# A change to a kernel

A Trainium2 kernel in raw Bass. Each change is traced through the code before it is run; then its result is given, and at the end why.

## The inputs

From the reference program:

~~~python
D_MODEL = 1024
BATCH = 1
SEQ = 512
DEPTH = 2
CHUNK = 64
HEAD_DIM = 64
NORM_EPS = 1e-6
D_FF = 2816
A_HEADS = 4
A_LEFT_CHUNKS = 8
A_REL_PAST = 128
A_REL_SIZE = CHUNK + A_REL_PAST
B_HEADS = 4
B_CONV = 4
C_Q_HEADS = 8
C_KV_HEADS = 2
C_WINDOW = 128
C_WINDOW_CHUNKS = C_WINDOW // CHUNK
ROPE_THETA = 10000.0
N_BRANCH = 3
N_ADA = 9
A_W = A_HEADS * HEAD_DIM
B_W = B_HEADS * HEAD_DIM
C_QW = C_Q_HEADS * HEAD_DIM
C_KVW = C_KV_HEADS * HEAD_DIM
IN_SIZES = (A_W, A_W, A_W, 3 * B_W, B_W, B_HEADS, B_HEADS, C_QW, C_KVW, C_KVW, N_BRANCH * D_MODEL)
IN_TOTAL = 3 * A_W + 4 * B_W + 2 * B_HEADS + C_QW + 2 * C_KVW + N_BRANCH * D_MODEL
F32 = jnp.float32
kernel_name = 'hybrid_chunk_causal_encoder_block'
_drawn_inputs = setup_inputs
def setup_inputs(seed: int = 0) -> dict:
    key = jax.random.key(seed)
    ks = jax.random.split(key, 24)
    def nrm(k, shape, scale):
        return jax.random.normal(k, shape, jnp.float32) * scale
    def gain(k, shape):
        return 1.0 + 0.05 * jax.random.normal(k, shape, jnp.float32)
    dt = jnp.exp(jax.random.uniform(ks[12], (DEPTH, B_HEADS), jnp.float32, math.log(1e-3), math.log(1e-1)))
    return {
        'x': nrm(ks[0], (BATCH, SEQ, D_MODEL), 1.0),
        'c': nrm(ks[1], (BATCH, D_MODEL), 1.0),
        'ada_w': nrm(ks[2], (DEPTH, D_MODEL, N_ADA * D_MODEL), 0.5 * D_MODEL ** -0.5),
        'ada_b': nrm(ks[3], (DEPTH, N_ADA * D_MODEL), 0.1),
        'ffn1_norm_g': gain(ks[4], (DEPTH, D_MODEL)),
        'ffn1_w_in': nrm(ks[5], (DEPTH, D_MODEL, 2 * D_FF), D_MODEL ** -0.5),
        'ffn1_w_out': nrm(ks[6], (DEPTH, D_FF, D_MODEL), D_FF ** -0.5),
        'mix_norm_g': gain(ks[7], (DEPTH, D_MODEL)),
        'mix_w_in': nrm(ks[8], (DEPTH, D_MODEL, IN_TOTAL), D_MODEL ** -0.5),
        'a_rel_bias': nrm(ks[9], (DEPTH, A_HEADS, A_REL_SIZE), 0.5),
        'b_conv_w': nrm(ks[10], (DEPTH, B_CONV, 3 * B_W), B_CONV ** -0.5),
        'b_a_log': jnp.log(jax.random.uniform(ks[11], (DEPTH, B_HEADS), jnp.float32, 1.0, 16.0)),
        'b_dt_bias': dt + jnp.log(-jnp.expm1(-dt)),
        'b_norm_g': gain(ks[13], (DEPTH, HEAD_DIM)),
        'c_sinks': nrm(ks[14], (DEPTH, C_Q_HEADS), 1.0),
        'w_up_a': nrm(ks[15], (DEPTH, A_W, D_MODEL), A_W ** -0.5),
        'w_up_b': nrm(ks[16], (DEPTH, B_W, D_MODEL), B_W ** -0.5),
        'w_up_c': nrm(ks[17], (DEPTH, C_QW, D_MODEL), C_QW ** -0.5),
        'mix_w_out': nrm(ks[18], (DEPTH, D_MODEL, D_MODEL), D_MODEL ** -0.5),
        'ffn2_norm_g': gain(ks[19], (DEPTH, D_MODEL)),
        'ffn2_w_in': nrm(ks[20], (DEPTH, D_MODEL, 2 * D_FF), D_MODEL ** -0.5),
        'ffn2_w_out': nrm(ks[21], (DEPTH, D_FF, D_MODEL), D_FF ** -0.5),
        'final_norm_g': gain(ks[22], (D_MODEL,)),
    }
def setup_inputs(seed=0):
    import zlib
    import numpy as np
    out = dict(_drawn_inputs(seed))
    spreads = {}
    factors = {'ffn1_norm_g': 5.019,
     'mix_norm_g': 3.318,
     'a_rel_bias': 3.478,
     'b_norm_g': 6.765,
     'c_sinks': 46.651,
     'ffn2_norm_g': 5.062}
    for name, (base, spread) in spreads.items():
        noise = np.random.default_rng([zlib.crc32(name.encode()), seed]).standard_normal(out[name].shape)
        drawn = base * np.exp(spread * noise) if base else spread * noise
        out[name] = jnp.asarray(drawn.astype(out[name].dtype))
    for name, factor in factors.items():
        out[name] = (out[name] * factor).astype(out[name].dtype)
    return out
~~~

## The kernel

This version passes the check below. Parts that the changes do not touch are left out, as marked.

~~~python
from contextlib import ExitStack
import numpy as np
import concourse.bass as bass
from concourse import mybir
F32 = mybir.dt.float32
F32R = mybir.dt.float32r
ALU = mybir.AluOpType
ACT = mybir.ActivationFunctionType
AX = mybir.AxisListType
P = 128
D_MODEL, SEQ, DEPTH = 1024, 512, 2
CHUNK, HEAD = 64, 64
D_FF = 2816
EPS = 1e-6
KD = D_MODEL // P
# ... lines 16 to 18 left out
KMAX = max(F_HALF)
ADA_FIRST, ADA_LAYER, ADA_MAIN = 16, 72, 56
ADA_LOTS = KD
RAW = 4
UNITS = 180
LAG = 3
SUB = 60
MIX = SUB
# ... lines 27 to 42 left out
    def __init__(self, sem, per_layer, credit=0):
        self.sem, self.per_layer, self.credit = sem, per_layer, credit
    def at(self, layer, n):
        return layer * self.per_layer + (n + self.credit)
def encoder_kernel(nc, a, out):
    ctx = ExitStack()
    with ctx:
        base = [16512]
        def place(name, shape, dt, at=None):
            size = 4 * int(np.prod(shape[1:]))
            size = (size + 31) // 32 * 32
            off = base[0] if at is None else at
            if at is None:
                base[0] += size
            return nc.alloc_sbuf_tensor_at(name, shape, dt, offset=off)
        A0 = base[0]
        base[0] += 65536
        x = place("x", [P, KD, SEQ], F32)
        uh = place("uh", [P, KD, SEQ], F32R)
        ul = place("ul", [P, KD, SEQ], F32R)
        RAW0 = base[0]
        raw = place("raw", [P, RAW, KMAX * P], F32)
        WH0 = base[0]
        wh = place("wh", [P, 2, KMAX * P], F32R)
        wl = place("wl", [P, 2, KMAX * P], F32R)
# ... lines 68 to 77 left out
        ident = place("ident", [P, P], F32)
# ... lines 79 to 87 left out
        cos = place("cos", [P, SEQ], F32)
        sin = place("sin", [P, SEQ], F32)
# ... lines 90 to 103 left out
        ab_T = place("ab_T", [8, SEQ], F32)
        warm = place("warm", [P, 2], F32)
        gate_hold = place("gate_hold", [P, SEQ], F32)
        ssq = place("ssq", [P, SEQ], F32)
        sq = place("sq", [P, 2, SEQ], F32)
        h32 = place("h32", [P, 2, SEQ], F32, A0 + 57344)
        silu_s = place("silu_s", [P, 2, SEQ], F32, A0 + 61440)
        hh = place("hh", [P, KMAX, SEQ], F32R, A0)
        hl = place("hl", [P, KMAX, SEQ], F32R, A0 + KMAX * 2048)
        t_buf = place("t_buf", [P, 4, SEQ], F32, A0 + 49152)
        ada0 = place("ada0", [P, 16, KD * P], F32, A0)
        oh = place("oh", [P, KD, SEQ], F32R, A0)
        ol = place("ol", [P, KD, SEQ], F32R, A0 + 16384)
        W0 = A0 + 32768
        bp = place("bp", [P, 8, SEQ], F32, W0)
# ... lines 119 to 121 left out
        wT = place("wT", [P, 2, SEQ], F32, A0)
# ... lines 123 to 127 left out
        Ym = place("Ym", [P, 8, CHUNK], F32, A0 + 30720)
        cT = place("cT", [P, 8, CHUNK], F32, A0 + 20480)
        eg = place("eg", [P, 2, 2, P], F32, A0 + 22528)
        pc = place("pc", [P, 6, SEQ], F32, W0)
# ... lines 132 to 137 stand in the diff
        sco = place("sco", [P, 8, 2 * P], F32, W0 + 16384)
        pT = place("pT", [P, TT, SEQ], F32, W0 + 24576)
        up_m = place("up_m", [P, 5, SEQ], F32, W0 + 12288)
        assert base[0] <= 229368, base[0]
        PS = ctx.enter_context(nc.psum_tensor("PS", [P, 8, SEQ], F32))
        gates_dram = nc.dram_tensor("gates_dram", (24, P, SEQ), F32, kind="Internal").ap()
        def sig(name, per_layer=0, credit=0):
            return Signal(ctx.enter_context(nc.semaphore(name)), per_layer, credit)
        arrived = [sig(f"arrived{j}", 16 * UNITS // RAW) for j in range(RAW)]
# ... lines 147 to 152 stand in the diff
        cond_done = sig("cond_done")
        layer_in = sig("layer_in", 16 * 5)
        x_in = sig("x_in")
        ada0_in = [sig(f"ada0_in{j}") for j in range(ADA_LOTS)]
# ... lines 157 to 168 left out
        uh_done = sig("uh_done", 24)
        ul_done = sig("ul_done", 24)
        silu_done = sig("silu_done", 44, 2)
# ... lines 172 to 177 left out
        in_done = sig("in_done", 44, 4)
# ... lines 179 to 261 left out
        def _(e):
# ... lines 263 to 275 left out
            def load(l, m, j, src, K):
                n = l * UNITS + (4 * m + j + 1)
                e.wait_ge(hi_ready.sem, n)
                e.wait_ge(lo_ready.sem, n)
                e.dma_start(raw[:, j, 0:K * P], src).then_inc(arrived[j].sem, 16)
            for l in range(DEPTH):
                def ffn(first, name):
                    m0 = first // RAW
                    for half, F in enumerate(F_HALF):
# ... lines 285 to 287 left out
                        m0 += F // 2
                        with e.Fori(0, 2) as i:
                            for j in range(4):
                                load(l, m0 + i, j, a[f"{name}_out{half}"][l * 8 + 4 * i + j], F)
# ... lines 292 to 299 left out
                with e.Fori(0, 11) as i:
                    for j in range(4):
                        load(l, MIX // RAW + i, j, a["mix_in"][l * 44 + 4 * i + j], KD)
                with e.Fori(0, 2) as i:
                    for j in range(4):
                        load(l, U_UP // RAW + i, j, a["mix_up"][l * 8 + 4 * i + j], KD)
                with e.Fori(0, 2) as i:
                    for j in range(4):
                        load(l, U_OUT // RAW + i, j, a["mix_out"][l * 8 + 4 * i + j], KD)
                ffn(2 * SUB, "ffn2")
# ... lines 310 to 315 left out
        def _(e):
# ... lines 317 to 323 left out
            for t, src in ((tri, "tri"), (same_chunk, "same_chunk"), (tri_c, "tri_c"), (later_c, "later_c"),
                           (ident_c, "ident_c"), (rot, "rot"), (cos, "cos"),
                           (sin, "sin"), (c_mask, "c_mask"), (a_mask, "a_mask")):
                e.dma_start(t[:, :], a[src]).then_inc(tables_in.sem, 16)
            e.dma_start(level_mask[:, :, :], a["level_mask"]).then_inc(tables_in.sem, 16)
# ... lines 329 to 331 left out
            for l in range(DEPTH):
                with e.Fori(0, ADA_MAIN // 2) as i:
                    for j in range(2):
                        load_unit(l, i, j, l * ADA_LAYER + 2 * i + (ADA_FIRST + j))
                with e.Fori(ADA_MAIN // 2, ADA_LAYER // 2) as i:
# ... lines 337 to 339 left out
        def _(e):
            e.wait_ge(consts_in.sem, 16 * 6)
            def unit(l, n, j, K, bank, xh, xl, waits=None, ks=None):
                ks = range(K) if ks is None else ks
                if ks[0] == 0:
                    e.wait_ge(lo_ready.sem, n + (1 + RAW))
                for k in ks:
                    if waits is not None:
                        waits(k)
                    for w, v in ((wh, xh), (wh, xl), (wl, xh)):
                        mm = e.matmul(PS[:, bank, :], w[:, j % 2, k * P:(k + 1) * P], v[:, k, :],
                                      start=(k == 0 and w is wh and v is xh), stop=(k == K - 1 and w is wl))
                if ks[-1] == K - 1:
                    mm.then_inc(unit_done.sem, 1)
            def first_pair(l, n, banks, s):
                for step in range(KD + LAG):
                    for j, k in ((0, step), (1, step - LAG)):
                        if not 0 <= k < KD:
                            continue
                        if k == 0:
                            e.wait_ge(lo_ready.sem, n + (j + 1 + RAW))
                        if j == 0:
                            e.wait_ge(uh_done.sem, uh_done.at(l, 8 * s + k + 1))
                        for w, v in ((wh, uh), (wl, uh), (wh, ul)):
                            if j == 0 and v is ul:
                                e.wait_ge(ul_done.sem, ul_done.at(l, 8 * s + k + 1))
                            mm = e.matmul(PS[:, banks[j], :], w[:, j, k * P:(k + 1) * P], v[:, k, :],
# ... lines 367 to 372 stand in the diff
                e.wait_ge(ssq_done.sem, ssq_done.at(l, 6 * (s + 1)))
                for t in range(TT):
                    e.matmul(PS[:, 6, t:t + 1], ssq[:, t * P:(t + 1) * P], ones_mean[:, 0:1],
                             start=t == 0, stop=False)
# ... lines 377 to 379 left out
                                  start=False, stop=t == TT - 1)
                mm.then_inc(norm_mm.sem, 1)
                e.wait_ge(rstd_done.sem, rstd_done.at(l, s + 1))
                for t in range(TT):
# ... lines 384 to 389 stand in the diff
                for half, F in enumerate(F_HALF):
                    def in_unit(i, j):
                        n = l * UNITS + 4 * i + (n0 + j)
                        f = l * 44 + 2 * i + (base_f + F_HALF[0] * half + j // 2)
                        e.wait_ge((h_done if j % 2 else silu_done).sem, f + 1)
# ... lines 395 to 402 stand in the diff
                            in_unit(i, j)
                    n0 += 2 * F
                    fs = base_f + (F_HALF[0] if half == 0 else 22)
                    with e.Fori(0, 2) as i:
                        for j in range(4):
                            n = l * UNITS + 4 * i + (n0 + j)
                            e.wait_ge(x_done.sem, l * 40 + 4 * i + (out_index(l, s, half, j) + 1))
                            def h_there(k):
                                if k >= F - 2:
                                    e.wait_ge(hl_done.sem, hl_done.at(l, fs - (F - 1 - k)))
                            unit(l, n, j, F, 4 + j % 2, hh, hl, h_there if j == 0 else None)
                    n0 += 8
            def mixing(l):
                def proj(m):
                    e.wait_ge(in_done.sem, l * 44 + (m + 1))
                    unit(l, l * UNITS + (MIX + m), m, KD, m % 4, uh, ul)
                at_quarter = [0]
                def gates(quarters):
                    for _ in range(quarters):
                        g, part = divmod(at_quarter[0], 4)
                        at_quarter[0] += 1
                        m = gate_unit(g)
                        if part == 0:
                            if g in (18, 23):
                                e.wait_ge(bias_done.sem, bias_done.at(l, TT if g == 18 else 2 * TT))
                            else:
                                e.wait_ge(in_done.sem, in_done.at(l, m if g >= 17 else m - 1))
                        unit(l, l * UNITS + (MIX + m), m, KD, gate_bank(g), uh, ul,
                             ks=range(2 * part, 2 * part + 2))
                def proj_a(i, ks=range(KD)):
                    if ks[0] == 0:
# ... lines 434 to 441 stand in the diff
                    for v, w in ((uh, ab_hi), (ul, ab_hi), (uh, ab_lo)):
                        mm = e.matmul(PS[0:8, 6, :], w[:, k, :], v[:, k, :],
                                      start=(k == 0 and v is uh and w is ab_hi), stop=(k == KD - 1 and w is ab_lo))
                mm.then_inc(ab_mm.sem, 1)
                for i in range(4):
                    proj(9 + i)
                    if i == 0:
                        e.wait_ge(tables_in.sem, 16 * 11)
                        e.wait_ge(ab_copied.sem, ab_copied.at(l, 1))
                        for t in range(TT):
                            mm = e.transpose(PS[:, 6, 8 * t:8 * t + 8], ab_T[:, t * P:(t + 1) * P], ident[0:8, 0:8])
# ... lines 453 to 465 left out
                e.wait_ge(in_done.sem, in_done.at(l, 14))
                e.wait_ge(ab_a.sem, ab_a.at(l, 5))
                e.wait_ge(ab_v.sem, ab_v.at(l, 5))
                halves = (slice(0, 64), slice(64, 128))
# ... lines 470 to 514 left out
                def by_token(t):
                    if t % 2:
                        e.wait_ge(tok_done.sem, tok_done.at(l, t))
                    elif t:
# ... lines 519 to 647 left out
                e.wait_ge(in_done.sem, in_done.at(l, M_A))
                scores_c(0)
                proj_a(0)
                for t in range(TT):
# ... lines 652 to 669 left out
                    for z, kt in enumerate(kts):
# ... lines 671 to 674 left out
                        for h in range(8):
                            mm = e.transpose(PS[:, 4 + h // 4, (h % 4) * P:(h % 4 + 1) * P],
                                             sco[:, h, kt * P:(kt + 1) * P], ident[:, :])
# ... lines 678 to 690 left out
                def scores_a(t):
                    for h in range(4):
                        r = slice(64 * (h % 2), 64 * (h % 2) + 64)
# ... lines 694 to 697 left out
                e.wait_ge(in_done.sem, in_done.at(l, gate_unit(19)))
                scores_a(0)
                for y in range(2):
                    for t in range(TT):
                        mm = e.transpose(PS[:, 4 + y, t * P:(t + 1) * P], pc[:, 4 + y, t * P:(t + 1) * P], ident[:, :])
                mm.then_inc(vt_mm.sem, 1)
                for t in range(TT):
# ... lines 705 to 712 left out
                    for kt in range(t + 1):
                        e.wait_ge(pt_done.sem, pt_done.at(l, n_pt + max(kt - 1, 0)))
                        for h in range(4):
                            sh = sco[:, 2 * h:2 * h + 2, :].rearrange("p a n -> p (a n)")
                            mm = e.transpose(PS[:, 4 + kt % 2, h * P:(h + 1) * P], sh[:, kt * P:(kt + 1) * P], ident[:, :])
# ... lines 718 to 721 left out
                    for two in range(2):
                        for kt in range(t + 1):
                            for h in (2 * two, 2 * two + 1):
                                r = slice(64 * (h % 2), 64 * (h % 2) + 64)
# ... lines 726 to 729 left out
                for d in range(KD):
                    n = l * UNITS + (U_UP + d)
                    e.wait_ge(mg_used.sem, l * 8 + (d + 1))
                    e.wait_ge(lo_ready.sem, n + (1 + RAW))
                    for b, ks in ((2, range(4, 8)), (1, range(2, 4)), (0, range(0, 2))):
                        if d == 0 and b == 0:
                            e.wait_ge(o_lo.sem, o_lo.at(l, 8))
                            e.wait_ge(in_done.sem, in_done.at(l, M_IN))
                        for k in ks:
                            for w, v in ((wh, oh), (wh, ol), (wl, oh)):
                                mm = e.matmul(PS[:, 3 * (d % 2) + b, :], w[:, d % 2, k * P:(k + 1) * P], v[:, k, :],
                                              start=(k == ks[0] and w is wh and v is oh),
                                              stop=(k == ks[-1] and w is wl))
                        mm.then_inc((up_part if b else unit_done).sem, 1)
                with e.Fori(0, 2) as i:
                    for j in range(4):
                        n = l * UNITS + 4 * i + (U_OUT + j)
# ... lines 747 to 749 left out
                        unit(l, n, j, KD, 6 + j % 2, uh, ul, m_there if j == 0 else None)
            for l in range(DEPTH):
                norm(l, 0)
                ffn(l, 0, 0)
                norm(l, 1)
                mixing(l)
# ... lines 756 to 767 stand in the diff
                        split(l, m0 + 1, i, j - 2, K)
# ... lines 769 to 779 stand in the diff
            def split(l, m0, i, j, K):
# ... lines 781 to 802 stand in the diff
                    e.activation(uh[:, k, :], t_buf[:, k % 4, :], ACT.Identity, bias=mod[:, k:k + 1])\
                        .then_inc(uh_done.sem, 1)
            def ffn(l, s, first, last):
                base_f = 22 * (s // 2)
                for half, F in enumerate(F_HALF):
                    f0 = base_f + F_HALF[0] * half
                    def use_in(i, j):
                        multiplied(l, first + j, i)
                        f = l * 44 + 2 * i + (f0 + j // 2)
                        if j % 2 == 0:
                            e.wait_ge(h_done.sem, f + 1)
                            e.activation(silu_s[:, j // 2, :], PS[:, j // 2, :], ACT.Silu).then_inc(silu_done.sem, 1)
                        else:
# ... lines 816 to 822 stand in the diff
                            d = 4 * i + j
                            if d == 1:
# ... lines 825 to 837 stand in the diff
                    e.activation(dst, PS[:, bank, :], ACT.Copy).then_inc(in_done.sem, 1)
                def project_a(i):
                    multiplied(l, MIX + M_A + i)
                    e.activation(pc[:, i, :], PS[:, 7, :], ACT.Copy).then_inc(in_done.sem, 1)
                    ahead(MIX + M_A + i)
                def gate_step(g):
                    m = gate_unit(g)
                    if g < 17:
                        ahead(MIX + m)
                    multiplied(l, MIX + m)
# ... lines 848 to 850 left out
                    e.activation(hold[:, :], PS[:, gate_bank(g), :], ACT.Copy).then_inc(in_done.sem, 1)
                    if g >= 17:
                        ahead(MIX + m)
                    e.wait_ge(in_done.sem, in_done.at(l, m + 1))
# ... lines 855 to 899 left out
                for q in range(PAIRS):
                    for lv in range(LEVELS):
                        g = LEVELS * q + lv
                        if lv >= 1:
                            e.wait_ge(y_mm.sem, y_mm.at(l, g + 1))
                            e.activation(Ym[:, :, :], PS[:, 5, :].rearrange("p (s n) -> p s n", s=8), ACT.Copy)\
                                .then_inc(y_done.sem, 1)
                        if GATE_AT[g] is not None:
# ... lines 908 to 911 left out
                    e.activation(u_val[:, 2 * q:2 * q + 2, :, :].rearrange("p t s n -> p (t s n)"), PS[:, 5, :], ACT.Copy)
                    for c in range(2):
                        by_chunk = wT[:, :, 2 * P * q:2 * P * (q + 1)].rearrange("p a (t c n) -> p c t a n", t=2, c=2)
                        last = e.activation(by_chunk[:, c, :, :, :], PS[:, 6 + c, 0:4 * CHUNK]
                                            .rearrange("p (t a n) -> p t a n", t=2, a=2), ACT.Copy)
                    last.then_inc(uw_done.sem, 1)
# ... lines 918 to 920 left out
                for c in range(2):
                    by_chunk = bp[:, 4:6, :].rearrange("p a n -> p (a n)").rearrange("p (u c n) -> p c u n", c=2, n=CHUNK)
                    last = e.activation(by_chunk[:, c, :, :], PS[:, 6 + c, :].rearrange("p (u n) -> p u n", n=CHUNK), ACT.Copy)
                last.then_inc(o_done.sem, 1)
# ... lines 925 to 934 left out
                def normalised_hi(i):
                    e.wait_ge(on_step.sem, on_step.at(l, 3 * (i + 1)))
                    e.activation(oh[:, 2 + i, :], bp[:, 4 + i, :], ACT.Copy).then_inc(ob_hi.sem, 1)
                def probs_T(n, banks, dst):
                    e.wait_ge(pt_mm.sem, pt_mm.at(l, n + 1))
                    e.activation(dst, banks, ACT.Copy).then_inc(pt_done.sem, 1)
                n = 0
                for t in range(TT):
# ... lines 943 to 962 left out
                    if t == 0:
                        normalised_hi(1)
                        e.wait_ge(vt_mm.sem, vt_mm.at(l, 1))
                        e.activation(v_tok[:, :, 0:P], PS[:, 6, :].rearrange("p (t n) -> p t n", t=TT), ACT.Copy)\
# ... lines 967 to 972 left out
                    e.activation(oh[:, 4:8, t * P:(t + 1) * P], PS[:, 6, :].rearrange("p (a n) -> p a n", a=4),
                                 ACT.Copy).then_inc(o_hi.sem, 1)
# ... lines 975 to 981 left out
                e.activation(v_tok[:, :, :].rearrange("p t (y n) -> p y t n", y=2),
                             PS[:, 4:6, :].rearrange("p y (t n) -> p y t n", t=TT), ACT.Copy).then_inc(vt_done.sem, 1)
                for t in range(TT):
                    w = (t + 1) * P
                    e.wait_ge(negmax_done.sem, negmax_done.at(l, 4 + t + 1))
                    for h in range(4):
                        sh = sco[:, 2 * h:2 * h + 2, :].rearrange("p a n -> p (a n)")
                        last = e.activation(sh[:, 0:w], sh[:, 0:w], ACT.Exp, bias=mx[:, 16 + h:17 + h],
                                            accum_out=mx[:, 32 + h:33 + h])
                    last.then_inc(exp_done.sem, 1)
# ... lines 992 to 1000 left out
                    e.activation(oh[:, 0:2, t * P:(t + 1) * P], PS[:, 6, 0:256].rearrange("p (a n) -> p a n", a=2),
                                 ACT.Copy).then_inc(o_hi.sem, 1)
                def sigmoids(d):
                    e.wait_ge(gate_back[d % 2].sem, gate_back[d % 2].at(l, 48 * (d // 2 + 1)))
                    for b in range(3):
                        last = e.activation(g_in[d % 2][b][:, :], g_in[d % 2][b][:, :], ACT.Sigmoid)
                    last.then_inc(sig_done.sem, 1)
# ... lines 1008 to 1010 left out
                for d in range(KD):
# ... lines 1012 to 1016 left out
                        sigmoids(d + 1)
                    e.wait_ge(merge_step.sem, merge_step.at(l, 2 * (d + 1)))
                    e.activation(uh[:, d, :], up_m[:, 3 + d % 2, :], ACT.Copy).then_inc(mh_done.sem, 1)
# ... lines 1020 to 1025 stand in the diff
                    square(l, 1, d)
            e.wait_ge(cond_in.sem, 16)
            e.activation(cond[:, :], cond[:, :], ACT.Silu).then_inc(cond_done.sem, 1)
            e.sem_inc(hi_ready.sem, RAW)
# ... lines 1030 to 1033 left out
            for l in range(DEPTH):
                norm(l, 0, 0)
                ffn(l, 0, 0, False)
                norm(l, 1, SUB)
                mixing(l)
                norm(l, 2, 2 * SUB)
                ffn(l, 2, 2 * SUB, True)
            root(DEPTH, 0)
        @block.vector
        def _(e):
            TTo, TS, STT = e.tensor_tensor, e.tensor_scalar, e.scalar_tensor_tensor
            def split(l, m0, i, j, K):
# ... lines 1046 to 1051 stand in the diff
                if d == 0 or d == KD - 1:
                    return
                e.wait_ge(sq_done.sem, sq_done.at(l, 8 * (s + 1) + d + 1))
                if d >= 2:
                    e.wait_ge(ssq_done.sem, ssq_done.at(l, 6 * (s + 1) + d - 1))
                TTo(ssq[:, :], ssq[:, :], sq[:, d % 2, :], ALU.add).then_inc(ssq_done.sem, 1)
            def inverse_root(l, s):
                e.wait_ge(root_done.sem, root_done.at(l, s + 1))
                e.reciprocal(rstd_tok[:, :], root_tok[:, :]).then_inc(rstd_done.sem, 1)
            def norm(l, s, n):
                e.wait_ge(ada_step.sem, ada_step.at(l, (0, 32, 56)[s]))
                q, v = bass.ds(l * 3 + s, 1), bass.ds(l * 72 + 24 * s, 16)
                TTo(mod[:, :], ada_sum[:, v], ada_b[:, v], ALU.add).then_inc(mod_done.sem, 1)
                e.wait_ge(mod_done.sem, mod_done.at(l, s + 1))
                STT(out=scale_eff[:, :], in0=mod[:, 8:16], scalar=1.0,
# ... lines 1067 to 1076 stand in the diff
                        e.wait_ge(ul_done.sem, ul_done.at(l, 8 * s + k - 3))
                    STT(out=t_buf[:, k % 4, :], in0=x[:, k, :], scalar=scale_eff[:, k:k + 1], in1=PS[:, 6, :],
                        op0=ALU.mult, op1=ALU.mult).then_inc(t_done.sem, 1)
                scaled(0)
                scaled(1)
                for k in range(KD):
                    e.wait_ge(uh_done.sem, uh_done.at(l, 8 * s + k + 1))
                    STT(out=ul[:, k, :], in0=t_buf[:, k % 4, :], scalar=mod[:, k:k + 1], in1=uh[:, k, :],
                        op0=ALU.add, op1=ALU.subtract).then_inc(ul_done.sem, 1)
# ... lines 1086 to 1103 left out
            def residual(l, s, half, d, bank):
                STT(out=x[:, d, :], in0=PS[:, bank, :], scalar=gate_eff[:, d:d + 1], in1=x[:, d, :],
                    op0=ALU.mult, op1=ALU.add).then_inc(x_done.sem, 1)
            def ffn(l, s, first, last):
                base_f = 22 * (s // 2)
                for half, F in enumerate(F_HALF):
                    f0 = base_f + F_HALF[0] * half
                    def use_in(i, j):
# ... lines 1112 to 1114 left out
                        multiplied(l, first + j, i)
                        e.wait_ge(silu_done.sem, f + 3)
# ... lines 1117 to 1120 left out
                        TTo(hl[:, slot, :].rearrange("p a n -> p (a n)"), h32[:, j // 2, :],
                            hh[:, slot, :].rearrange("p a n -> p (a n)"), ALU.subtract).then_inc(hl_done.sem, 1)
                        if s == 0:
                            for b in range(2):
# ... lines 1125 to 1131 stand in the diff
                    def use_out(i, j):
                        multiplied(l, first + j, i)
                        residual(l, s, half, 4 * i + j, 4 + j % 2)
                        if half == 1:
                            add_square(l, s, 4 * i + j)
                        if s == 0 and (half == 0 or i == 0):
# ... lines 1138 to 1148 stand in the diff
                        .then_inc(ab_v.sem, 1)
                    e.wait_ge(ab_v.sem, ab_v.at(l, 3))
                    STT(out=by_t(0), in0=by_t(192), scalar=-1.0,
                        in1=sc[:, 224:228].unsqueeze(1).broadcast_to([P, TT, 4]), op0=ALU.mult, op1=ALU.mult)\
                        .then_inc(ab_v.sem, 1)
                e.wait_ge(ab_hi_done.sem, ab_hi_done.at(l, 1))
                e.wait_ge(tables_in.sem, 16 * 11)
                TTo(ab_lo[:, :, :], ab_raw[:, :, :], ab_hi[:, :, :], ALU.subtract).then_inc(ab_lo_done.sem, 1)
                by_t = lambda c: sc[:, c:c + 16].rearrange("p (t s) -> p t s", t=TT)
                for m in range(14):
# ... lines 1159 to 1165 left out
                    if m == 13:
# ... lines 1167 to 1170 left out
                        TTo(sc[:, 208:224], sc[:, 144:160], sc[:, 128:144], ALU.subtract).then_inc(ab_v.sem, 1)
                    ahead(MIX + m)
                    if m < 6:
                        e.wait_ge(in_done.sem, in_done.at(l, m + 1))
# ... lines 1175 to 1178 left out
                        for back in (1, 2, 3):
                            e.wait_ge(conv_step.sem, conv_step.at(l, 3 * m + back))
                            STT(out=y[:, back:], in0=v[:, :SEQ - back], scalar=conv_w[:, m, 3 - back:4 - back],
# ... lines 1182 to 1205 left out
                def differences(q):
                    e.wait_ge(gcb_mm.sem, gcb_mm.at(l, q + 1))
                    TTo(lT[q][:, :, :], ps8(4 if q else 5), sc[:, 128 + 8 * q:136 + 8 * q].unsqueeze(2)
                        .broadcast_to([P, 8, CHUNK]), ALU.subtract).then_inc(diff_done.sem, 1)
                def products(q, x2, dst):
                    for par in range(2):
                        last = TTo(dst[:, :, 2 * par:2 * par + 2, :],
                                   PS[:, 2 + par, 256 * x2:256 * x2 + 256].rearrange("p (t a n) -> p t a n", t=2, a=2),
                                   tiles(dcy)[:, :, 2 * par:2 * par + 2, :], ALU.mult)
                    last.then_inc(mask_step.sem, 1)
# ... lines 1216 to 1238 left out
                def rope(i):
                    e.wait_ge(rot_mm.sem, rot_mm.at(l, i + 1))
                    TTo(sq[:, i % 2, :], PS[:, 2 + i // 4, :], sin[:, :], ALU.mult).then_inc(rot_step.sem, 1)
                    TTo(ct[i][:, :], ct[i][:, :], cos[:, :], ALU.mult).then_inc(rot_step.sem, 1)
# ... lines 1243 to 1248 left out
                for q in range(PAIRS):
# ... lines 1250 to 1261 left out
                    TTo(Um[:, :, :], by_s(ident_c[:, :]), cT[:, :, :], ALU.subtract).then_inc(u_done.sem, 1)
                    for lv in range(LEVELS):
                        g = LEVELS * q + lv
                        if lv == 0:
                            e.wait_ge(y_mm.sem, y_mm.at(l, g + 1))
                            TTo(Tm[:, :, :], by_s(ident_c[:, :]), ps8(7), ALU.subtract).then_inc(tm_done.sem, 1)
# ... lines 1268 to 1273 left out
                        if lv >= 1:
                            e.wait_ge(z_mm.sem, z_mm.at(l, 5 * q + lv))
                            if lv < LEVELS - 1:
                                TTo(Tm[:, :, :], Tm[:, :, :], ps8(7), ALU.subtract).then_inc(tm_done.sem, 1)
                            e.wait_ge(u_done.sem, u_done.at(l, g))
                            TTo(Um[:, :, :], Um[:, :, :], ps8(6), ALU.subtract).then_inc(u_done.sem, 1)
# ... lines 1280 to 1294 left out
                for n in range(NCH):
                    t, pb = n // 2, 64 * (n % 2)
                    e.wait_ge(ws_mm.sem, ws_mm.at(l, n + 1))
                    for par in range(2):
                        v = u_val[pb:pb + 64, t, 2 * par:2 * par + 2, :]
                        last = TTo(v, v, PS[pb:pb + 64, 2 + par, 0:2 * HEAD].rearrange("p (a n) -> p a n", a=2),
                                   ALU.subtract)
                    last.then_inc(vnew_done.sem, 1)
# ... lines 1303 to 1305 left out
                    for pair in range(2):
                        last = STT(out=st[:, n + 1, pair, :], in0=st[:, n, pair, :], scalar=egl[:, t, pair, n % 2:n % 2 + 1],
                                   in1=PS[:, 4 + n % 2, pair * HEAD:(pair + 1) * HEAD], op0=ALU.mult, op1=ALU.add)
                    last.then_inc(st_done.sem, 1)
# ... lines 1310 to 1322 left out
                def normalised_lo(i):
                    e.wait_ge(ob_hi.sem, ob_hi.at(l, i + 1))
                    TTo(ol[:, 2 + i, :], bp[:, 4 + i, :], oh[:, 2 + i, :], ALU.subtract).then_inc(ob_lo.sem, 1)
                def scaled_scores_c(t):
# ... lines 1327 to 1339 left out
                    TTo(mx[:, 24:32], small[:, 16:24], mx[:, 8:16], ALU.subtract).then_inc(s_step.sem, 1)
# ... lines 1341 to 1350 left out
                def output_lo_c(t):
                    e.wait_ge(o_hi.sem, o_hi.at(l, t + 1))
                    TTo(ol[:, 4:8, t * P:(t + 1) * P], PS[:, 6, :].rearrange("p (a n) -> p a n", a=4),
                        oh[:, 4:8, t * P:(t + 1) * P], ALU.subtract).then_inc(o_lo.sem, 1)
# ... lines 1355 to 1357 left out
                ahead(MIX + M_A)
# ... lines 1359 to 1361 left out
                for t in range(1, TT):
                    scaled_scores_c(t)
                    ahead(MIX + M_A + 2 * t - 1)
                    output_lo_c(t - 1)
                    probs_c(t)
                    ahead(MIX + (M_A + 2 * t if t < TT - 1 else gate_unit(17)))
                ahead(MIX + gate_unit(18))
# ... lines 1369 to 1391 left out
                def output_lo_a(t):
                    e.wait_ge(o_hi.sem, o_hi.at(l, 4 + t + 1))
                    TTo(ol[:, 0:2, t * P:(t + 1) * P], PS[:, 6, 0:256].rearrange("p (a n) -> p a n", a=2),
                        oh[:, 0:2, t * P:(t + 1) * P], ALU.subtract).then_inc(o_lo.sem, 1)
                for t in range(TT):
                    scaled_scores_a(t)
                    if t:
                        ahead(MIX + gate_unit(18 + t))
                        output_lo_a(t - 1)
                    probs_a(t)
                ahead(MIX + gate_unit(22))
                ahead(MIX + gate_unit(23))
                output_lo_a(TT - 1)
                def merged_lo(d):
                    e.wait_ge(mh_done.sem, mh_done.at(l, d + 1))
                    TTo(ul[:, d, :], up_m[:, 3 + d % 2, :], uh[:, d, :], ALU.subtract).then_inc(ml_done.sem, 1)
                for d in range(KD):
# ... lines 1409 to 1412 left out
                    for b in (2, 1):
                        e.wait_ge(up_part.sem, up_part.at(l, 2 * d + 3 - b))
                        last = TTo(up_m[:, b, :], g_in[d % 2][b][:, :], PS[:, 3 * (d % 2) + b, :], ALU.mult)
                    last.then_inc(mg_part.sem, 1)
# ... lines 1417 to 1426 left out
                    if d >= 1:
                        merged_lo(d - 1)
                merged_lo(KD - 1)
                for d in range(KD):
# ... lines 1431 to 1436 stand in the diff
            for s in (lo_ready, unit_done, silu_done, h_done, x_done, in_done, mg_used):
                e.sem_inc(s.sem, s.credit)
            e.wait_ge(cond_done.sem, 1)
            for lot in range(ADA_LOTS):
# ... lines 1441 to 1445 left out
            for l in range(DEPTH):
                norm(l, 0, 0)
                ffn(l, 0, 0, False)
                norm(l, 1, SUB)
                mixing(l)
                norm(l, 2, 2 * SUB)
                ffn(l, 2, 2 * SUB, True)
            inverse_root(DEPTH, 0)
            e.wait_ge(rstd_mm.sem, 3 * DEPTH + 1)
# ... lines 1455 to 1457 left out
def _units(w, cols):
    L, K, _ = w.shape
    w = w[:, :, cols].reshape(L, K // P, P, len(cols) // P, P)
    return np.ascontiguousarray(w.transpose(0, 3, 2, 1, 4)).reshape(-1, P, K // P * P)
# ... lines 1462 to 1464 left out
def _layout(i):
    f32 = np.float32
    L = DEPTH
    i = {k: np.asarray(v) for k, v in i.items()}
    o = {}
    o["x"] = _cols(i["x"].reshape(SEQ, D_MODEL)).transpose(0, 2, 1)
# ... lines 1471 to 1475 left out
    F = D_FF // P
    pairs = np.stack([np.arange(D_FF).reshape(F, P), D_FF + np.arange(D_FF).reshape(F, P)], 1).reshape(-1)
# ... lines 1478 to 1508 left out
    o["ident"] = np.eye(P, dtype=f32)
# ... lines 1510 to 1525 left out
    o["cos"] = np.tile(np.cos(ang).astype(f32), (4, 1))
# ... lines 1527 to 1544 left out
~~~

## The check

Each version is built for the chip and then run in the instruction-level simulator with its race detector on. The run must end, and the outputs must be finite and agree with the reference within bounds. A version can fail by a data race, a semaphore race, a deadlock, NaN or inf, wrong values, a read of memory that it has not written, or a refusal by the build. The simulator fills memory that was never written with NaN and refuses most reads of bytes that still belong to an earlier tile.

## Change 1, to the kernel above

~~~diff
--- before.py
+++ after.py
@@ -132,6 +132,7 @@
         tails = [RAW0 + j * KMAX * 512 + 4096 for j in range(4)] + [WH0 + j * KMAX * 512 + 4096 for j in range(4)]
         ct = [place(f"ct{j}", [P, SEQ], F32, tails[j]) for j in range(6)]
         g_in = [[place(f"g_in{q}{b}", [P, SEQ], F32, tails[3 * q + b]) for b in range(3)] for q in range(2)]
+        third = [[place(f"third{v}{b}", [P, SEQ], F32R, tails[2 * v + b]) for b in range(2)] for v in range(2)]
         lT = [place("lT0", [P, 8, CHUNK], F32, A0 + 24576), place("lT1", [P, 8, CHUNK], F32, tails[6])]
         dcy = place("dcy", [P, 8, CHUNK], F32, tails[7])
         v_tok = place("v_tok", [P, TT, 2 * P], F32, W0 + 12288)
@@ -147,6 +148,9 @@
         hi_ready = sig("hi_ready", UNITS, RAW)
         lo_ready = sig("lo_ready", UNITS, RAW)
         unit_done = sig("unit_done", UNITS, 2)
+        third_hi = sig("third_hi", 3)
+        third_lo = sig("third_lo", 3)
+        second_hi = sig("second_hi", 3)
         consts_in = sig("consts_in")
         tables_in = sig("tables_in")
         cond_in = sig("cond_in")
@@ -367,6 +371,28 @@
                                           start=(k == 0 and w is wh and v is uh), stop=(k == KD - 1 and v is ul))
                         if k == KD - 1:
                             mm.then_inc(unit_done.sem, 1)
+            def first_rows(l, n, banks, s):
+                for j in range(2):
+                    e.wait_ge(lo_ready.sem, n + (j + 1 + RAW))
+                for k in range(KD):
+                    for v in (uh, ul):
+                        e.wait_ge((uh_done if v is uh else ul_done).sem, (uh_done if v is uh else ul_done).at(l, 8 * s + k + 1))
+                        for j in range(2):
+                            for w in ((wh, wl) if v is uh else (wh,)):
+                                mm = e.matmul(PS[:, banks[j], :], w[:, j, k * P:(k + 1) * P], v[:, k, :],
+                                              start=(k == 0 and w is wh and v is uh), stop=(k == KD - 1 and v is ul))
+                            if k == KD - 1 and v is ul:
+                                mm.then_inc(unit_done.sem, 1)
+            def third_unit(l, s, bank):
+                e.wait_ge(third_lo.sem, third_lo.at(l, s))
+                for k in range(KD):
+                    for v, x in ((0, uh), (0, ul), (1, uh)):
+                        mm = e.matmul(PS[:, bank, :], third[v][k // 4][:, k % 4 * P:(k % 4 + 1) * P], x[:, k, :],
+                                      start=(k == 0 and v == 0 and x is uh), stop=(k == KD - 1 and v == 1))
+                mm.then_inc(unit_done.sem, 1)
+            def keep_busy(count):
+                for _ in range(count):
+                    e.matmul(PS[:, 3, 0:256], ident[:, :], cos[:, 0:256], start=True, stop=True)
             def settle():
                 e.sem_inc(settled.sem, 1)
             def norm(l, s):
@@ -384,6 +410,10 @@
                     mm = e.matmul(PS[:, 6, t * P:(t + 1) * P], rstd_tok[:, t:t + 1].broadcast_to([P, P]), ident[:, :],
                                   start=True, stop=True)
                 mm.then_inc(rstd_mm.sem, 1)
+                if (l, s) == (0, 1):
+                    e.wait_ge(tables_in.sem, 16 * 11)
+                if l < DEPTH and (l, s) != (0, 0):
+                    keep_busy(3)
             def ffn(l, s, first):
                 base_f = 22 * (s // 2)
                 n0 = first
@@ -395,8 +425,13 @@
                         unit(l, n, j, KD, (0, 2, 1, 3)[j], uh, ul)
                     if half == 0:
                         e.wait_ge(h_done.sem, h_done.at(l, base_f - 1))
-                        first_pair(l, l * UNITS + n0, (0, 2), s)
-                        in_unit(0, 2)
+                        if (l, s) == (0, 0):
+                            first_pair(l, l * UNITS + n0, (0, 2), s)
+                            in_unit(0, 2)
+                        else:
+                            first_rows(l, l * UNITS + n0, (0, 2), s)
+                            e.wait_ge(silu_done.sem, silu_done.at(l, base_f))
+                            third_unit(l, s, 1)
                         in_unit(0, 3)
                     with e.Fori(1 - half, F // 2) as i:
                         for j in range(4):
@@ -434,8 +469,10 @@
                         e.wait_ge(in_done.sem, in_done.at(l, M_A + i))
                     unit(l, l * UNITS + (MIX + M_A + i), M_A + i, KD, 7, uh, ul, ks=ks)
                 e.wait_ge(in_done.sem, l * 44 + 2)
-                first_pair(l, l * UNITS + MIX, (0, 1), 1)
-                for m in range(2, 9):
+                first_rows(l, l * UNITS + MIX, (0, 1), 1)
+                e.wait_ge(in_done.sem, in_done.at(l, -1))
+                third_unit(l, 1, 2)
+                for m in range(3, 9):
                     proj(m)
                 e.wait_ge(ab_lo_done.sem, ab_lo_done.at(l, 1))
                 for k in range(KD):
@@ -756,12 +793,14 @@
                 norm(l, 2)
                 ffn(l, 2, 2 * SUB)
             norm(DEPTH, 0)
-        def steps(e, l, first, count, K, nxt, split, use, but_last=False):
+        def steps(e, l, first, count, K, nxt, split, use, but_last=None, third_known=None):
             bodies, m0 = count // 4, first // 4
-            def body(i, last):
+            def body(i, last, known=None):
                 for j in range(4):
-                    if last and but_last and j == 3:
-                        pass
+                    if last and but_last is not None and j == 3:
+                        but_last()
+                    elif known is not None and j == 0:
+                        known()
                     elif j < 2:
                         split(l, m0, i, j + 2, K)
                     elif not last:
@@ -769,11 +808,12 @@
                     elif nxt is not None:
                         split(l, m0 + 1, i, j - 2, nxt)
                     use(i, j)
+            peeled = 1 if third_known is not None or bodies == 2 else 0
+            if peeled:
+                body(0, False, third_known)
             if bodies > 2:
-                with e.Fori(0, bodies - 1) as i:
+                with e.Fori(peeled, bodies - 1) as i:
                     body(i, False)
-            else:
-                body(0, False)
             body(bodies - 1, True)
         @block.scalar
         def _(e):
@@ -781,22 +821,38 @@
                 e.wait_ge(arrived[j].sem, l * (16 * UNITS // RAW) + 16 * i + 16 * (m0 + 1))
                 e.wait_ge(unit_done.sem, l * UNITS + 4 * i + (4 * m0 + j + 1))
                 e.activation(wh[:, j % 2, 0:K * P], raw[:, j, 0:K * P], ACT.Copy).then_inc(hi_ready.sem, 1)
+            def split_third(l, s, n):
+                e.wait_ge(arrived[2].sem, l * (16 * UNITS // RAW) + 16 * (n // 4 + 1))
+                e.wait_ge(lo_ready.sem, l * UNITS + (n + RAW))
+                for b in range(2):
+                    last = e.activation(third[0][b][:, :], raw[:, 2, b * SEQ:(b + 1) * SEQ], ACT.Copy)
+                last.then_inc(third_hi.sem, 1)
+            def third_split(l, s):
+                e.wait_ge(third_hi.sem, third_hi.at(l, s))
+                e.sem_inc(hi_ready.sem, 1)
+            def split_second(l, n, part):
+                if part == 0:
+                    e.wait_ge(arrived[1].sem, l * (16 * UNITS // RAW) + 16 * (n // 4 + 1))
+                    e.wait_ge(unit_done.sem, l * UNITS + (n + 2))
+                e.activation(wh[:, 1, part * SEQ:(part + 1) * SEQ], raw[:, 1, part * SEQ:(part + 1) * SEQ], ACT.Copy)\
+                    .then_inc((hi_ready if part else second_hi).sem, 1)
             def multiplied(l, n, i=0):
                 e.wait_ge(unit_done.sem, l * UNITS + 4 * i + (n + 3))
             def square(l, s, d):
                 if d >= 3:
                     e.wait_ge(ssq_done.sem, ssq_done.at(l, 6 * (s + 1) + d - 2))
                 e.activation(ssq[:, :] if d == 0 else sq[:, d % 2, :], x[:, d, :], ACT.Square).then_inc(sq_done.sem, 1)
-            def splits(l, s, n):
-                if s == 0:
-                    split(l, n // 4, 0, 0, KD)
-                split(l, n // 4, 0, 1, KD)
             def root(l, s):
                 e.wait_ge(norm_mm.sem, norm_mm.at(l, s + 1))
                 e.activation(root_tok[:, :], PS[:, 6, 0:TT], ACT.Sqrt, bias=eps[:, 0:1]).then_inc(root_done.sem, 1)
             def norm(l, s, n):
-                root(l, s)
-                splits(l, s, n)
+                if (l, s) == (0, 0):
+                    root(l, s)
+                    split(l, n // 4, 0, 0, KD)
+                    split(l, n // 4, 0, 1, KD)
+                else:
+                    split_second(l, n, 1)
+                    root(l, s)
                 e.wait_ge(mods_done.sem, mods_done.at(l, s + 1))
                 for k in range(KD):
                     e.wait_ge(t_done.sem, t_done.at(l, 8 * s + k + 1))
@@ -816,7 +872,8 @@
                             e.wait_ge(h_done.sem, f + 3)
                             dst = hh[:, bass.ds(2 * i + j // 2, 1), :].rearrange("p a n -> p (a n)")
                             e.activation(dst, h32[:, j // 2, :], ACT.Copy).then_inc(hh_done.sem, 1)
-                    steps(e, l, first, 2 * F, KD, F, split, use_in)
+                    apart = half == 0 and (l, s) != (0, 0)
+                    steps(e, l, first, 2 * F, KD, F, split, use_in, None, (lambda: third_split(l, s)) if apart else None)
                     first += 2 * F
                     def use_out(i, j):
                         if half == 1:
@@ -825,13 +882,22 @@
                                 e.activation(warm[:, 0:1], eps[:, 0:1], ACT.Sqrt)
                             e.wait_ge(x_done.sem, x_done.at(l, out_index(l, s, half, d) + 1))
                             square(l, s, d)
-                    steps(e, l, first, 8, F, KD if half == 0 or not last else None, split, use_out, half == 1)
+                    def early():
+                        n, (l2, s2) = first + 8, (l, 1) if s == 0 else (l + 1, 0)
+                        if l2 < DEPTH:
+                            split_third(l, s2, n)
+                            split_second(l, n, 0)
+                    steps(e, l, first, 8, F, None if half == 1 and l == DEPTH - 1 and last else KD, split, use_out,
+                          early if half == 1 else None)
                     first += 8
             def mixing(l):
                 e.wait_ge(layer_in.sem, layer_in.at(l, 80))
                 e.activation(ab_hi[:, :, :], ab_raw[:, :, :], ACT.Copy).then_inc(ab_hi_done.sem, 1)
                 def ahead(n):
-                    split(l, (n + 2) // 4, 0, (n + 2) % 4, KD)
+                    if n == MIX:
+                        third_split(l, 1)
+                    else:
+                        split(l, (n + 2) // 4, 0, (n + 2) % 4, KD)
                 def project(m, dst, bank):
                     ahead(MIX + m)
                     multiplied(l, MIX + m)
@@ -1020,6 +1086,9 @@
                 for d in range(KD):
                     if d < KD - 1:
                         ahead(U_OUT + d)
+                    else:
+                        split_third(l, 2, 2 * SUB)
+                        split_second(l, 2 * SUB, 0)
                     if d == 1:
                         e.activation(warm[:, 0:1], eps[:, 0:1], ACT.Sqrt)
                     e.wait_ge(x_done.sem, x_done.at(l, out_index(l, 1, 0, d) + 1))
@@ -1046,6 +1115,23 @@
                 e.wait_ge(hi_ready.sem, l * UNITS + 4 * i + (4 * m0 + j + 1 + RAW))
                 TTo(wl[:, j % 2, 0:K * P], raw[:, j, 0:K * P], wh[:, j % 2, 0:K * P], ALU.subtract)\
                     .then_inc(lo_ready.sem, 1)
+            def split_third(l, s):
+                e.wait_ge(third_hi.sem, third_hi.at(l, s))
+                for b in range(2):
+                    last = TTo(third[1][b][:, :], raw[:, 2, b * SEQ:(b + 1) * SEQ], third[0][b][:, :], ALU.subtract)
+                last.then_inc(third_lo.sem, 1)
+            def third_split(l, s):
+                e.wait_ge(third_lo.sem, third_lo.at(l, s))
+                e.sem_inc(lo_ready.sem, 1)
+            def split_second(l, s, n, part):
+                if part:
+                    e.wait_ge(hi_ready.sem, l * UNITS + (n + 2 + RAW))
+                else:
+                    e.wait_ge(second_hi.sem, second_hi.at(l, s))
+                half = slice(part * SEQ, (part + 1) * SEQ)
+                last = TTo(wl[:, 1, half], raw[:, 1, half], wh[:, 1, half], ALU.subtract)
+                if part:
+                    last.then_inc(lo_ready.sem, 1)
             def multiplied(l, n, i=0):
                 e.wait_ge(unit_done.sem, l * UNITS + 4 * i + (n + 3))
             def add_square(l, s, d):
@@ -1067,10 +1153,14 @@
                     in1=norm_g[:, q, :].rearrange("p a n -> p (a n)"), op0=ALU.add, op1=ALU.mult)\
                     .then_inc(mods_done.sem, 1)
                 e.wait_ge(mods_done.sem, mods_done.at(l, s + 1))
-                inverse_root(l, s)
-                if s == 0:
+                if (l, s) == (0, 0):
+                    inverse_root(l, s)
                     split(l, n // 4, 0, 0, KD)
-                split(l, n // 4, 0, 1, KD)
+                    split(l, n // 4, 0, 1, KD)
+                else:
+                    split_second(l, s, n, 0)
+                    split_second(l, s, n, 1)
+                    inverse_root(l, s)
                 e.wait_ge(rstd_mm.sem, rstd_mm.at(l, s + 1))
                 def scaled(k):
                     if k >= 4:
@@ -1125,7 +1215,8 @@
                                 ada_main(l, 2 * i + (j // 2 + 16 * half), b)
                         elif half == 0:
                             ada_next(l, i + ADA_MAIN // 2, j // 2)
-                    steps(e, l, first, 2 * F, KD, F, split, use_in)
+                    apart = half == 0 and (l, s) != (0, 0)
+                    steps(e, l, first, 2 * F, KD, F, split, use_in, None, (lambda: third_split(l, s)) if apart else None)
                     first += 2 * F
                     if half == 0:
                         gate_mods(l, s)
@@ -1138,11 +1229,19 @@
                             ada_main(l, 2 * i + (j // 2 + 12 + 14 * half), j % 2)
                         elif s == 2 and half == 0 and j % 2:
                             ada_next(l, i + (ADA_MAIN // 2 + 6), j // 2)
-                    steps(e, l, first, 8, F, KD if half == 0 or not last else None, split, use_out, half == 1)
+                    def early():
+                        l2, s2 = (l, 1) if s == 0 else (l + 1, 0)
+                        if l2 < DEPTH:
+                            split_third(l2, s2)
+                    steps(e, l, first, 8, F, None if half == 1 and l == DEPTH - 1 and last else KD, split, use_out,
+                          early if half == 1 else None)
                     first += 8
             def mixing(l):
                 def ahead(n):
-                    split(l, (n + 2) // 4, 0, (n + 2) % 4, KD)
+                    if n == MIX:
+                        third_split(l, 1)
+                    else:
+                        split(l, (n + 2) // 4, 0, (n + 2) % 4, KD)
                 def ab_decay():
                     e.wait_ge(ab_a.sem, ab_a.at(l, 4))
                     STT(out=sc[:, 192:208], in0=sc[:, 64:80], scalar=0.0, in1=sc[:, 112:128], op0=ALU.max, op1=ALU.add)\
@@ -1431,6 +1530,8 @@
                     n = U_OUT + d
                     if d < KD - 1:
                         ahead(n)
+                    else:
+                        split_third(l, 2)
                     multiplied(l, n)
                     residual(l, 1, 0, d, 6 + d % 2)
                     add_square(l, 1, d)
~~~

### Trace

1. The hunks in order.
 - SBUF: `third[v][b]`, F32R [P,512], aliases `tails[2*v+b]`.
 - Semaphores: `third_hi`, `third_lo`, `second_hi`, 3 per layer, no credit.
 - PE: `first_rows`, `third_unit`, `keep_busy` (bank 3, reading `ident` and `cos`), and a `tables_in` wait in `norm(0,1)`.
 - PE ffn and mixing: unit 2 now comes from `third` (banks 1 and 2).
 - `steps`: `but_last` becomes a callable, and body 0 can be peeled.
 - Scalar: `split_third`, `third_split`, `split_second`, reordered `norm`, `early`, `ahead(MIX)`, and d=7 of the mixing output.
 - Vector: the same set of changes.

2. Sizes. `t_buf` at A0+49152 follows `hh` and `hl`, two of KMAX*2048 bytes, which fits KMAX=12 and F_HALF=(12,10). A raw slot is 6144 bytes and its tail is bytes 4096..6143, or 2048 bytes = SEQ*4. `third[0]` is the tails of raw 0 and 1; `third[1]` is the tails of raw 2 and 3. No new space is taken. A K=8 load ends at byte 4096 and misses the tail; a K=10 load ends at 5120 and a K=12 load at 6144, and both hit it.

3. Does the scalar write `third[0]` while K=10 weights are still read? For `early` in (0,0), half 1, n=first+8=60. `split_third` waits `lo_ready >= n+4 = 64`; with credit 4 that is units 0..59 subtracted, so raw 0..3 are fully read. The vector writes `third[1]` after its own splits of those slots and after `third_hi`, which follows the scalar's reads in order. Units 60 to 63 are K=8 loads. No overlap.

4. Can a later K=12 load hit `third` before the PE reads it? In ffn2 from n=120, the first K=12 load is unit n+24, waiting `hi_ready >= n+25`, i.e. unit n+20 split. That split waits `unit_done >= n+21`, units through n+18. Unit n+2 is among them, so `third` has been consumed.

5. Mixing's tail users. `g_in` is last read in the merge; the new `split_third(l,2,120)` sits at scalar d=7, after the wait on `x_done` for d=6, which follows all merges. `ct` is the other user. Its first writes are in omitted lines; rope touches it late, and scalar `project(m)` waits for unit m, so any m>=2 is after `third_unit`. The destinations for m=0 and 1 are not printed, and no printed line puts them in `ct`.

6. Signal arithmetic. Producers run in order (0,1),(0,2),(1,0),(1,1),(1,2), giving values 1..5. The waits `at(l,s)`=3l+s are 1,2,3,4,5. `third_hi`, `third_lo` and `second_hi` agree.

7. Is `hi_ready` still one per unit? After unit n: n+5. `split_second` part 1 makes n+6, `third_split` n+7, then split of unit n+3 n+8. Part 0 increments only `second_hi`. The vector waits `n+2+RAW`=n+6 for part 1, right. `lo_ready` goes n+5, n+6, n+7 alike. A load into slot 2 (unit n+6) waits both >= n+7, after both halves of the third split.

8. `sem_inc` is a sequencer action, and the Trainium skill's PSUM page warns that it may fire before earlier engine work completes. Scalar `third_split` first waits `third_hi`, and its last engine increment of `hi_ready` was followed by `root` and by `t_done` waits that depend on it. The vector waits `third_lo` and, since part 1, has waited on `rstd_mm`. Neither can overtake.

9. Layer crossing. At l=0, s=2, first=172: j=2 of the last body splits slot 0 of m0+1=44 with i=1. It waits `arrived[0] >= 16+720=736`, the next layer's first load, and `unit_done >= 4+177=181`, units 0..178. Then `split_third` has n=180 and waits `arrived[2] >= 16*46=736` and `lo_ready >= 184`. `split_second` waits `unit_done >= 182`. In norm(1,0) the vector waits `hi_ready >= 180+6=186` = 4+182 units. At l=1 the last `nxt` is None and `early` does nothing, so no unit 360 is awaited.

10. Deadlock in `early`? The scalar's `split_third` needs load n+2, which needs hi and lo n+3, both past by j=1. The vector at j=3 waits `third_hi`, for which the scalar needs only the vector's work through j=2. Scalar part 0 then waits for the last out unit n-1. The PE needs there `lo_ready` for n-1 and `x_done` of an earlier d on bank 5. Vector d=6 work needs `sq_done` of d=6, done before scalar `early`. No ring. Mixing d=7 has the same shape: unit 119 awaited with 122, scalar squares through 6 done.

11. Norm order: scalar part 1 waits nothing, then `root` needs `norm_mm`; the vector waits `second_hi`, hi, then `root_done`. The PE's ssq matmuls precede its `lo_ready` waits. It runs through.

12. `wh[:,1]` and `wl[:,1]`: part 0 waits on unit n-1, their last reader. The vector inherits it through `second_hi`. The PE reads after `lo_ready` n+6, raised on the later subtract of the in-order vector queue, the earlier half being before it.

13. `first_rows`: per bank the products are wh·uh, wl·uh, wh·ul. Start is only on k=0 wh·uh, stop on k=7 wh·ul; banks (0,2) or (0,1) are distinct, so interleaved start flags do not clear one another. `third_unit` makes the same three with `third[v][k//4]`, k%4 columns: eight blocks. Bank 1's `silu_done.at(l,base_f)`=44l+base_f+2 equals the old in_unit(0,2) wait. Bank 2's `in_done.at(l,-1)`=44l+3 equals `proj(2)`.

14. `keep_busy` on bank 3: after an ffn, the last vector read precedes `hl_done`, which the out units awaited at k=F-1. After mixing, bank 3 was read for the d=7 merge, before the output units. No collision. `cos`: the wait is 176 and eleven loads raise it. Those loads are issued before the `ADA_MAIN` loads of the same queue, and the vector needs `ada_step` 32 for this very norm, so they cannot lie behind it.

15. `steps`: 24 units give 6 bodies, peeled 0, loop 1..4, last 5. 20 units give loop 0..3, last 4. 8 units give bodies 0 and 1. Unit n+2 is replaced only in body 0, j=0; in mixing, `ahead(MIX)` replaces the same unit. Unit n+3's split still waits for n+1.

16. Operands: `third` is F32R against F32R `uh`/`ul`, written by ACT and DVE as `wh`/`wl` are. `keep_busy` is F32 on both sides, 256 columns.

17. Forecast: every count and alias closes. The riskiest new access is the scalar's write of `third[0]` into raw tails just used by K=10 weights, closed by `e.wait_ge(lo_ready.sem, l * UNITS + (n + RAW))`. What remains is the unprinted destination of the first mixing projections.

Verdict before the run: it passes the check (chance of passing: 85 in 100).

### Result

The version passed the check. It also gave the right result on a Trainium2 chip.

## Why change 1 passed

A near version failed with a data race:

~~~text
RaceCondition: Single-core race (core 0)
WRITE(wh_53) without proper synchronization with prior op READ(wh_53) which is PE instruction #1568, but this WRITE is only synchronized with PE instructions through #1566.
Prior Instruction I-2262 :  PE Matmult out=[dt.float32@PS_set+2560:[[4096, 128], [1, 512]]] in=[dt.float32r@hl_99_set:[[6144, 128], [1, 512]], dt.float32r@wh_53_set+1536:[[3072, 128], [1, 128]]] start_tensor_calc=False stop_tensor_calc=False tile_size=(128, 128) tile_position=(0, 0) 
[cut]
~~~

From that version to this one:

~~~diff
--- before.py
+++ after.py
@@ -834,5 +834,5 @@
                 if part == 0:
                     e.wait_ge(arrived[1].sem, l * (16 * UNITS // RAW) + 16 * (n // 4 + 1))
-                    e.wait_ge(unit_done.sem, l * UNITS + (n + 1))
+                    e.wait_ge(unit_done.sem, l * UNITS + (n + 2))
                 e.activation(wh[:, 1, part * SEQ:(part + 1) * SEQ], raw[:, 1, part * SEQ:(part + 1) * SEQ], ACT.Copy)\
                     .then_inc((hi_ready if part else second_hi).sem, 1)
~~~

The easiest place to break is the early write of the next norm's second weight block. `split_second` part 0 writes the first half of `wh[:, 1, ...]` during the last body of the ffn (or at `d == 7` of mixing), while the PE may still be multiplying the last output unit, n-1. That unit has odd `j`, so it reads the same slot.

`unit_done` carries a credit of 2, so a value of n+2 means units through n-1 have completed. `e.wait_ge(unit_done.sem, l * UNITS + (n + 2))` therefore puts the write after the slot's last reader. The vector's write of `wl[:, 1, ...]` inherits that order through `second_hi`.

The near version waited for n+1, which proves only units through n-2. Its message shows the matching read: `wh_53_set+1536` is slot 1 at k=0, `PS_set+2560` is bank 5, and the moving operand is `hl_99_set`, so this is an odd-`j` ffn output unit. The write was ordered only through PE instruction #1566, and the read is #1568. The message does not print the writer; it is likely the `ACT.Copy` in `split_second` part 0.

The awaited count comes from the code's credit arithmetic, and the message confirms the rule: a write to a reused slot that another engine reads must be ordered after its last reader. The passing chip run is separate evidence.

The trace in hindsight. The forecast was right. Step 12 decided it: "Part 0 waits on unit n-1, their last reader", which recounts as n+2 less the credit of 2, or n units, 0 to n-1. Step 10 also holds: that longer wait closes no ring.

One step is too wide. Step 15 says "24 units give 6 bodies, peeled 0, loop 1..4", but in ffn (0, 0) `third_known` is None and `bodies` is 6, so `peeled` is 0 and the loop runs 0..4. The verdict is unaffected.

Step 5 left the first two projections' destinations open on left-out lines; the passing run reported no conflict there. Step 14's bank 3 claim after mixing also leans on left-out waits. Step 17 named the raw tails as riskiest, while the near version broke on `wh`.

To carry over. When a weight split is moved ahead of the previous phase's end, subtract the semaphore's credit from the awaited count and check that the last unit covered is the last reader of the same double-buffer slot.
